# A change to a kernel

A Trainium2 kernel in raw Bass. Each change is traced through the code before it is run; then its result is given, and at the end why.

## The inputs

From the reference program:

~~~python
D_MODEL = 1024
BATCH = 1
SEQ = 256
DEPTH = 2
MEM_LEN = 256
EPS = 1e-6
N_A = DEPTH // 2
N_B = DEPTH - N_A
SSM_EXPAND = 2
D_INNER = SSM_EXPAND * D_MODEL
SSM_HEADDIM = 64
SSM_HEADS = D_INNER // SSM_HEADDIM
SSM_GROUPS = 4
SSM_HPG = SSM_HEADS // SSM_GROUPS
D_STATE = 128
D_CONV = 4
SSD_CHUNK = 256
CONV_DIM = D_INNER + 2 * SSM_GROUPS * D_STATE
IN_PROJ_DIM = D_INNER + CONV_DIM + SSM_HEADS
ATT_HEADS = 16
ATT_HEADDIM = D_MODEL // ATT_HEADS
MOBA_BLOCK = 256
MOBA_TOPK = 3
Q_CHUNK = 64
REL_BUCKETS = 32
REL_MAX_DIST = 128
MEM_HEADS = 4
MEM_HEADDIM = D_MODEL // MEM_HEADS
D_FF = -(-8 * D_MODEL // (3 * 256)) * 256
SEQ_ALIGN = 256
kernel_name = 'yoco_ssd_moba_hybrid'
_drawn_inputs = setup_inputs
def setup_inputs(seed: int = 0) -> dict:
    key = jax.random.key(seed)
    ks = jax.random.split(key, 32)
    f32 = jnp.float32
    D = D_MODEL
    def nrm(k, shape, fan_in):
        return jax.random.normal(k, shape, f32) * (fan_in ** -0.5)
    def gain(k, shape):
        return 1.0 + 0.05 * jax.random.normal(k, shape, f32)
    dt0 = jnp.exp(jax.random.uniform(ks[7], (N_A, SSM_HEADS), f32)
                  * (math.log(0.1) - math.log(0.001)) + math.log(0.001))
    dt0 = jnp.maximum(dt0, 1e-4)
    return {
        'x': jax.random.normal(ks[0], (BATCH, SEQ, D), f32),
        'mem': jax.random.normal(ks[1], (BATCH, MEM_LEN, D), f32),
        'mix_pre_g': gain(ks[2], (DEPTH, D)),
        'mix_post_g': gain(ks[3], (DEPTH, D)),
        'ssm_w_in': nrm(ks[4], (N_A, D, IN_PROJ_DIM), D),
        'ssm_conv_w': nrm(ks[5], (N_A, D_CONV, CONV_DIM), D_CONV),
        'ssm_conv_b': 0.01 * jax.random.normal(ks[6], (N_A, CONV_DIM), f32),
        'ssm_dt_bias': dt0 + jnp.log(-jnp.expm1(-dt0)),
        'ssm_a_log': jnp.log(jax.random.uniform(ks[8], (N_A, SSM_HEADS), f32, 1.0, 16.0)),
        'ssm_d': gain(ks[9], (N_A, SSM_HEADS)),
        'ssm_norm_g': gain(ks[10], (N_A, D_INNER)),
        'ssm_w_out': nrm(ks[11], (N_A, D_INNER, D), D_INNER),
        'kv_norm_g': gain(ks[12], (D,)),
        'w_kv': nrm(ks[13], (D, 2 * D), D),
        'moba_w_q': nrm(ks[14], (N_B, D, D), D),
        'moba_w_o': nrm(ks[15], (N_B, D, D), D),
        'rel_bias': 0.5 * jax.random.normal(ks[16], (REL_BUCKETS, ATT_HEADS), f32),
        'mem_norm_g': gain(ks[17], (D,)),
        'mem_pre_g': gain(ks[18], (DEPTH, D)),
        'mem_post_g': gain(ks[19], (DEPTH, D)),
        'mem_w_q': nrm(ks[20], (DEPTH, D, D), D),
        'mem_w_kv': nrm(ks[21], (DEPTH, D, 2 * D), D),
        'mem_w_o': nrm(ks[22], (DEPTH, D, D), D),
        'ffn_pre_g': gain(ks[23], (DEPTH, D)),
        'ffn_post_g': gain(ks[24], (DEPTH, D)),
        'ffn_w_gu': nrm(ks[25], (DEPTH, D, 2 * D_FF), D),
        'ffn_w_down': nrm(ks[26], (DEPTH, D_FF, D), D_FF),
    }
def setup_inputs(seed=0):
    import zlib
    import numpy as np
    out = dict(_drawn_inputs(seed))
    spreads = {}
    factors = {'ssm_conv_b': 4.614}
    for name, (base, spread) in spreads.items():
        noise = np.random.default_rng([zlib.crc32(name.encode()), seed]).standard_normal(out[name].shape)
        drawn = base * np.exp(spread * noise) if base else spread * noise
        out[name] = jnp.asarray(drawn.astype(out[name].dtype))
    for name, factor in factors.items():
        out[name] = (out[name] * factor).astype(out[name].dtype)
    return out
~~~

## The kernel

This version passes the check below. Parts that the changes do not touch are left out, as marked.

~~~python
import math
from contextlib import ExitStack
import concourse.bass as bass
from concourse import mybir
F32, F32R, BF16 = mybir.dt.float32, mybir.dt.float32r, mybir.dt.bfloat16
ALU = mybir.AluOpType
ACT = mybir.ActivationFunctionType
AX = mybir.AxisListType
P = 128
D = 1024
S = 256
ST = S // P
KD = D // P
EPS = 1e-6
DI = 2 * D
SSM_HEADS, SSM_GROUPS, NSTATE, HD = 32, 4, 128, 64
XT = DI // P
CONV = DI + 2 * SSM_GROUPS * NSTATE
CT = CONV // P
GT = XT // SSM_GROUPS
TAPS = 4
DFF = 2816
FT = DFF // P
AH = 16
MH = 4
BUCKETS, MAX_DIST = 32, 128
SLOTS = 4
UNIT = 2048
TC = UNIT // KD
MR = UNIT // D
NEG = -1e30
G_ROW, D_ROW = 32, 64
CAUS = P + S
C_ID, C_TRI, C_CAUS, C_HOT, C_END = 0, P, P + S, 2 * P + S, 2 * P + 2 * S
MOBA_UNITS = [(name, i) for i in range(D // TC) for name in ("mk", "mv")]
KIND = {"xbc": "T", "z": "T", "w_out": "M", "k0": "T", "v0": "V", "q0": "T", "wo0": "M", "gu0": "T", "down0": "M",
        "mq": "T", "mk": "T", "mv": "V", "mo": "M", "k1": "T", "v1": "V", "q1": "T", "wo1": "M", "gu1": "T", "down1": "M"}
PIECES = [
# ... lines 39 to 43 left out
LAG = 2
WARM = [10, 6]
BLAG = 1
CB_STEP = 2
SSD_FILLS = {1: ("k0", 0, 0), 3: ("k0", 0, 1), 4: ("k0", 1, 0), 6: ("k0", 1, 1), 7: ("k0", 2, 0), 9: ("k0", 2, 1),
             10: ("k0", 3, 0), 12: ("k0", 3, 1), 13: ("v0", 0, 0), 15: ("v0", 0, 1), 16: ("v0", 1, 0), 17: ("v0", 1, 1)}
U = {}
NAME_OF = []
# ... lines 52 to 55 left out
NUNITS = len(NAME_OF)
SSD_SPLITS = {}
# ... lines 58 to 60 left out
def freed_by(name, i):
    if name == "params" or name == "xbc":
        return "dve"
    if name in ("gu0", "gu1"):
        return "dve" if i % 2 else "act"
    return "act"
BANKED = [("params", 0)] + [n for n in NAME_OF if KIND[n[0]] != "M"]
V_OF = {n: v for v, n in enumerate(BANKED)}
FREED = []
# ... lines 70 to 74 left out
def reversed_last(ap):
    dims = [list(d) for d in ap.ap]
    step, n = dims[-1]
    dims[-1] = [-step, n]
    return bass.AP(ap.tensor, ap.offset + step * (n - 1), dims)
def program(nc, A, out):
    bias_rows = nc.dram_tensor("bias_rows", [AH, 3 * P], F32).ap()
    def row_tiles(w, k0, k, c0, c):
        return w[k0 * P:(k0 + k) * P, c0:c0 + c].rearrange("(k p) n -> p k n", p=P)
# ... lines 84 to 106 left out
    with ExitStack() as ctx:
        at = [16512]
        def place(name, shape, dtype, offset=None):
            size = math.prod(shape[1:]) * (2 if dtype == BF16 else 4)
            where = at[0] if offset is None else offset
            if offset is None:
                at[0] += -(-size // 32) * 32
            return nc.alloc_sbuf_tensor_at(name, shape, dtype, offset=where)
        def sem(name):
            return ctx.enter_context(nc.semaphore(name))
# ... lines 117 to 138 left out
        eps_col, one_col = small[:, 0:1], small[:, 1:2]
        phase = -(-at[0] // 128) * 128
        PHASE = 49152
# ... lines 142 to 145 left out
        xbc = place("xbc", [P, CT, S], F32, phase + 16384)
        y_lo = place("y_lo", [P, XT, S], F32R, phase)
        y_hi = place("y_hi", [P, XT, S], F32R, phase + 16384)
# ... lines 149 to 168 left out
        def shared(name, shape, dtype, offset):
            t = place(name, shape, dtype, scratch + offset)
            return t, offset + math.prod(shape[1:]) * (2 if dtype == BF16 else 4)
        conv_acc, o = shared("conv_acc", [P, 2, 2, S], F32, 0)
        xtok, o = shared("xtok", [P, 3, ST, P], F32, 0)
# ... lines 174 to 182 left out
        ysum, o = shared("ysum", [P, 2, S], F32, o)
        rs, o = shared("rs", [P, 2, S], F32, o)
# ... lines 185 to 195 left out
        bank = ctx.enter_context(nc.psum_tensor("bank", [P, 8, 512], F32))
# ... lines 197 to 226 left out
        conv_first, conv_silu = sem("conv_first"), sem("conv_silu")
        cb_mm, cb_ready = sem("cb_mm"), sem("cb_ready")
        xtok_mm, xtok_ready = sem("xtok_mm"), sem("xtok_ready")
        row_mm, decay_ready, mt_ready = sem("row_mm"), sem("decay_ready"), sem("mt_ready")
        y_mm, y_ready, ysq_ready, ssq_mm, rs_ready = sem("y_mm"), sem("y_ready"), sem("ysq_ready"), sem("ssq_mm"), sem("rs_ready")
        ysum_added = sem("ysum_added")
        yn_ready, y_hi_done, y_lo_done = sem("yn_ready"), sem("y_hi_done"), sem("y_lo_done")
        a_mm, a_neg, a_exp, a_norm = sem("a_mm"), sem("a_neg"), sem("a_exp"), sem("a_norm")
        a_turned, a_probT, a_out, a_hi, a_lo = sem("a_turned"), sem("a_probT"), sem("a_out"), sem("a_hi"), sem("a_lo")
        b_mm, b_read, b_neg, b_exp, b_norm = sem("b_mm"), sem("b_read"), sem("b_neg"), sem("b_exp"), sem("b_norm")
        b_turned, b_probT, b_out, b_hi, b_lo = sem("b_turned"), sem("b_probT"), sem("b_out"), sem("b_hi"), sem("b_lo")
        bias_loaded = sem("bias_loaded")
        h_hi, h_lo = sem("h_hi"), sem("h_lo")
        stored = sem("stored")
        class Own:
            def __init__(self, eng, s):
                self.eng, self.sem, self.n = eng, s, 0
            def mark(self, ins):
                ins.then_inc(self.sem, 1)
                self.n += 1
            def wait(self, i=0, per=0):
                self.eng.wait_ge(self.sem, self.n + i * per if per else self.n)
        TURN_GAIN = [A["mix_pre_g"][0], A["mem_norm_g"], A["mem_pre_g"][0], A["ffn_pre_g"][0],
                     A["mix_pre_g"][1], A["kv_norm_g"], A["mem_pre_g"][1], A["ffn_pre_g"][1]]
        POST_GAIN = [A["mix_post_g"][0], A["mem_post_g"][0], A["ffn_post_g"][0],
                     A["mix_post_g"][1], A["mem_post_g"][1], A["ffn_post_g"][1]]
        POST_TURN = [2, 3, 4, 6, 7, None]
        M_OF_POST = ["w_out", "wo0", "down0", "mo", "wo1", "down1"]
        def stat_col(n, t, after):
            return 4 + 4 * n + (2 * t + after if POST_TURN[n] is not None else t)
        def last_unit(name):
            return max(u for (n, _), u in U.items() if n == name)
        def units_ahead(n):
            last = last_unit(M_OF_POST[n])
            return last + (2 if last + 1 < NUNITS and NAME_OF[last + 1][0] == "gu1" else 3)
        def added(k):
            return (GT - 1) * (k // GT) + k % GT
        def every_row(row):
            return bass.AP(row.tensor, row.offset, [[0, P]] + [list(d) for d in row.ap])
        block = ctx.enter_context(nc.Block())
        @block.sync
        def _(sp):
            def load(u):
                name, i = NAME_OF[u]
                if u >= SLOTS:
                    sp.wait_ge(w_used, u - SLOTS + 1)
                src = unit_source(name, i)
                dst = raw[:, u % SLOTS, :].rearrange("p (k n) -> p k n", n=src.shape[-1])
                sp.dma_start(dst, src).then_inc(w_loaded[u % SLOTS], 16)
            for t in range(ST):
                sp.dma_start(x[:, t, :], A["x"][0, t * P:(t + 1) * P, :]).then_inc(x_loaded[t], 16)
            sp.dma_start(pre_row[:], every_row(TURN_GAIN[0])).then_inc(pre_first, 16)
            sp.dma_start(const[:, 0:P], A["consts"][:, 0:P]).then_inc(ident_loaded, 16)
            load(0)
            sp.wait_ge(par_cleared, 1)
            sp.dma_start(par_rows[0:TAPS * CT, 0, :], A["ssm_conv_w"][0].rearrange("k (c p) -> (k c) p", p=P)).then_inc(par_loaded, 16)
            sp.dma_start(par_rows[0:CT, 1, :], A["ssm_conv_b"][0].rearrange("(c p) -> c p", p=P)).then_inc(par_loaded, 16)
            sp.dma_start(par_rows[G_ROW:G_ROW + XT, 1, :], A["ssm_norm_g"][0].rearrange("(c p) -> c p", p=P)).then_inc(par_loaded, 16)
            sp.dma_start(d_pair[D_ROW:D_ROW + XT, :], A["ssm_d"][0].rearrange("(c e) -> c e", e=2)).then_inc(par_loaded, 16)
            load(1)
            sp.dma_start(const[:, P:C_HOT], A["consts"][:, P:C_HOT]).then_inc(const_loaded, 16)
# ... lines 288 to 338 left out
        def _(pe):
            ident = const[:, C_ID:C_ID + P]
            tri_ones = const[:, C_TRI:C_TRI + S]
            def product(dst, passes, first, last):
                for n, (a, b) in enumerate(passes):
                    ins = pe.matmul(dst, a, b, start=first and n == 0, stop=last and n == len(passes) - 1,
                                    skip_group_check=True)
                return ins
            def t_unit(slot, b, act_hi, act_lo, halves=range(2)):
                for c in halves:
                    for k in range(KD):
                        cols = slice(k * TC + c * P, k * TC + (c + 1) * P)
                        wh, wl = hi[:, slot, cols], lo[:, slot, cols]
                        ins = product(bank[:, b, c * S:(c + 1) * S],
                                      [(wh, act_hi[:, k, :]), (wh, act_lo[:, k, :]), (wl, act_hi[:, k, :])],
                                      k == 0, k == KD - 1)
                return ins
            def v_unit(slot, b, act_hi, act_lo, halves=range(2)):
                for t in halves:
                    for k in range(KD):
                        cols = slice(k * TC, (k + 1) * TC)
                        ah, al = act_hi[:, k, t * P:(t + 1) * P], act_lo[:, k, t * P:(t + 1) * P]
                        ins = product(bank[:, b, t * TC:(t + 1) * TC],
                                      [(ah, hi[:, slot, cols]), (ah, lo[:, slot, cols]), (al, hi[:, slot, cols])],
                                      k == 0, k == KD - 1)
                return ins
            def banked(name, i, act_hi, act_lo, free=None):
                u, v = U[(name, i)], V_OF[(name, i)]
                e, n = free or FREED[v - 2]
                pe.wait_ge(t_out[e], n)
                pe.wait_ge(w_lo_done, u + 1)
                f = t_unit if KIND[name] == "T" else v_unit
                f(u % SLOTS, v % 2, act_hi, act_lo).then_inc(w_used, 1)
            def fill(name, *units):
                for i in units:
                    banked(name, i, memT_hi, memT_lo)
            def fill_half(name, i, half):
                u, v = U[(name, i)], V_OF[(name, i)]
                if half == 0:
                    e, n = FREED[v - 2]
                    pe.wait_ge(t_out[e], n)
                    pe.wait_ge(w_lo_done, u + 1)
                f = t_unit if KIND[name] == "T" else v_unit
                ins = f(u % SLOTS, v % 2, memT_hi, memT_lo, [half])
                if half:
                    ins.then_inc(w_used, 1)
            def loop_t(name, iters, free_of_slot):
                u0, v0 = U[(name, 0)], V_OF[(name, 0)]
                for e, n in FREED[v0 - 2:v0]:
                    pe.wait_ge(t_out[e], n)
                with pe.Fori(0, iters) as i:
                    for j in range(5):
                        if j:
                            e, n = free_of_slot(j, i)
                            pe.wait_ge(t_out[e], n)
                        if j < 4:
                            pe.wait_ge(w_lo_done, i * 4 + (u0 + j + 1))
                            t_unit((u0 + j) % SLOTS, (v0 + j) % 2, actT_hi, actT_lo).then_inc(w_used, 1)
            def m_part(name, act_hi, act_lo, ready):
                n = last_unit(name) - U[(name, 0)] + 1
                steps = [(i, t) for i in range(n - 2) for t in range(ST)] + [(i, t) for t in range(ST) for i in (n - 2, n - 1)]
                for i, t in steps:
                    u = U[(name, i)]
                    if t == 0:
                        ready(i)
                        pe.wait_ge(w_lo_done, u + 1)
                    for r in range(MR):
                        k = i * MR + r
                        ah, al = act_hi[:, k, t * P:(t + 1) * P], act_lo[:, k, t * P:(t + 1) * P]
                        for half in range(2):
                            cols = slice(r * D + half * 512, r * D + half * 512 + 512)
                            wh, wl = hi[:, u % SLOTS, cols], lo[:, u % SLOTS, cols]
                            ins = product(bank[:, 4 + 2 * t + half, :], [(ah, wh), (ah, wl), (al, wh)],
                                          k == 0, k == n * MR - 1)
                    if t == ST - 1:
                        ins.then_inc(w_used, 1)
                    elif i == n - 1:
                        ins.then_inc(m_half, 1)
            def turn(k, name=None, i=0):
                if name:
                    fill(name, i)
                for t in range(ST):
                    if name and t:
                        fill_half(name, i + 1, 0)
                    pe.wait_ge(u_ready, 2 * k + t + 1)
                    for half in range(2):
                        for q in range(4):
                            c = (half * 4 + q) * P
                            ins = pe.transpose(bank[:, 4 + 2 * t + half, q * P:(q + 1) * P], ntmp[:, t, c:c + P], ident)
                        ins.then_inc(turned, 1)
                if name:
                    fill_half(name, i + 1, 1)
            def turn_done(k):
                pe.wait_ge(turn_lo, 4 * k + 4)
            def warm(n):
                with pe.Fori(0, n):
                    for _ in range(4):
                        pe.matmul(bank[:, 2, 0:S], cum3[:, 0:P], cum3[:, 0:S], start=True, stop=True, skip_group_check=True)
            pe.wait_ge(zeros_made, 1)
            warm(WARM[0])
# ... lines 439 to 446 left out
            def steps():
                pe.wait_ge(dtw_lo_done, 1)
                for k in range(KD):
                    ins = product(bank[0:SSM_HEADS, 6, 0:S],
                                  [(dtw_hi[:, k, :], actT_hi[:, k, :]), (dtw_hi[:, k, :], actT_lo[:, k, :]), (dtw_lo[:, k, :], actT_hi[:, k, :])],
                                  k == 0, k == KD - 1)
                ins.then_inc(dt_mm, 1)
            def steps_turned():
                pe.wait_ge(dt_copied, 1)
                for t in range(ST):
                    ins = pe.transpose(bank[:, 7, t * SSM_HEADS:(t + 1) * SSM_HEADS], dt_heads[0:SSM_HEADS, t * P:(t + 1) * P],
                                       ident[0:SSM_HEADS, 0:SSM_HEADS])
                ins.then_inc(dt_turned, 1)
# ... lines 460 to 467 left out
            def cumulate():
                pe.wait_ge(const_loaded, 16)
                pe.wait_ge(dt_ready, 1)
                e, n = FREED[V_OF[("xbc", CONV // TC - 1)]]
                pe.wait_ge(t_out[e], n)
                adt = adt3[:, :, 0, :]
                product(bank[:, 2, 0:32], [(tri_ones[:, 0:P], adt[:, 0, :])], True, True)
                product(bank[:, 2, 32:64], [(tri_ones[:, P:S], adt[:, 0, :]), (tri_ones[:, 0:P], adt[:, 1, :])], True, True)
                three = [adt3[:, t].rearrange("p n h -> p (n h)") for t in range(ST)]
                product(bank[0:3 * SSM_HEADS, 3, 0:S], [(three[0], tri_ones)], True, False)
                product(bank[0:3 * SSM_HEADS, 3, P:S], [(three[1], tri_ones[:, 0:P])], False, True).then_inc(cum_mm, 1)
            for i in range(DI // TC):
                banked("z", i, actT_hi, actT_lo, FREED[V_OF[("xbc", 9)]] if i < 2 else None)
                if i == 0:
                    steps()
                if i == 1:
                    steps_turned()
                if i == 3:
                    pe.wait_ge(dt_biased, 1)
                    turn(1)
                if i == 4:
                    cumulate()
                if i == 6:
                    pe.wait_ge(rows_loaded, 64)
                    pe.wait_ge(cum_ready, 1)
                    product(bank[0:AH, 2, 0:S], [(relb[:], hot[:])], True, True).then_inc(brow_mm, 1)
            turn_done(1)
            pe.wait_ge(conv_silu, CT // 2)
            def ssd_y(j):
                g = j // GT
                pe.wait_ge(mt_ready, j + 1)
                if j >= 2:
                    pe.wait_ge(y_ready, j - 1)
                for e in range(2):
                    rows = slice(e * HD, (e + 1) * HD)
                    pe.matmul(bank[rows, 3 + j % 2 * 3, 0:S], xtok[:, j % 3, 0, rows], mt[:, j % 3, e, 0:S],
                              start=True, stop=False, skip_group_check=True)
                    ins = pe.matmul(bank[rows, 3 + j % 2 * 3, P:S], xtok[:, j % 3, 1, rows], mt[:, j % 3, e, S:CAUS],
                                    start=False, stop=True, skip_group_check=True)
                ins.then_inc(y_mm, 1)
            def ssd_ssq(g):
                if g:
                    pe.wait_ge(rs_ready, g)
                pe.wait_ge(ysum_added, (GT - 1) * (g + 1))
                product(bank[:, 7, 0:S], [(tri_ones[:, P:S], ysum[:, g % 2, :])], True, True).then_inc(ssq_mm, 1)
            def ssd_cb(g):
                Bt, Ct = xbc[:, XT + g, :], xbc[:, XT + SSM_GROUPS + g, :]
                product(bank[:, 2, 0:S], [(Bt[:, 0:P], Ct)], True, True)
                product(bank[:, 2, S:CAUS], [(Bt[:, P:S], Ct[:, P:S])], True, True).then_inc(cb_mm, 1)
            pe.wait_ge(brow_ready, 1)
            ssd_cb(0)
            for j in range(XT + LAG + 2):
                if j < XT:
                    g = j // GT
                    if j == 0 or j % GT == CB_STEP + 1 and g + 1 < SSM_GROUPS:
                        pe.wait_ge(cb_ready, g + 2 if j else 1)
                    if j:
                        pe.wait_ge(xtok_ready, j)
                    for t in range(ST):
                        ins = pe.transpose(bank[:, 2, t * P:(t + 1) * P], xbc[:, j, t * P:(t + 1) * P], ident)
                    ins.then_inc(xtok_mm, 1)
                    for e in range(2):
                        h = 2 * j + e
                        if h >= 2:
                            pe.wait_ge(decay_ready, h - 1)
                        one = sel_bf[:, h:h + 1].broadcast_to([P, P])
                        row = bank[:, 4 + h % 2, 0:CAUS]
                        pe.matmul(row, one, cum3[:], start=True, stop=False, skip_group_check=True)
                        diagonal = row.rearrange("p (b n) -> p b n", n=P)[:, 0:3:2, :]
                        pe.matmul(diagonal, id_bf[:], mask_bf[:], start=False, stop=True, skip_group_check=True).then_inc(row_mm, 1)
                    if j % GT == CB_STEP and g + 1 < SSM_GROUPS:
                        pe.wait_ge(xtok_ready, j + 1)
                        ssd_cb(g + 1)
                if j > LAG + 1 and (j - LAG - 2) % GT == GT - 1:
                    ssd_ssq((j - LAG - 2) // GT)
                if j < XT:
                    if j in SSD_FILLS:
                        fill_half(*SSD_FILLS[j])
                if LAG <= j < XT + LAG:
                    ssd_y(j - LAG)
                if j >= XT and j in SSD_FILLS:
                    fill_half(*SSD_FILLS[j])
            pe.wait_ge(rs_ready, SSM_GROUPS)
            m_part("w_out", y_hi, y_lo, lambda i: pe.wait_ge(y_lo_done, i * MR // GT + 1))
            turn(2, "v0", 2)
            def memory_attention(layer):
                h0 = layer * MH
                query = f"q{layer}"
                def scores(h):
                    for name, i in ((f"k{layer}", 3), (f"v{layer}", 3), (query, h))[0 if h == 0 else 2:]:
                        e, n = FREED[V_OF[(name, i)]]
                        pe.wait_ge(t_out[e], n)
                    b = 4 + h % 2
                    if h >= 2:
                        pe.wait_ge(a_exp, h0 + h - 1)
                    for t in range(ST):
                        for kk in range(2):
                            ins = pe.matmul(bank[:, b, t * S:(t + 1) * S], qT[:, 2 * h + kk, t * P:(t + 1) * P],
                                            memK[:, 2 * h + kk, :], start=kk == 0, stop=kk == 1, skip_group_check=True)
                    ins.then_inc(a_mm, 1)
                banked(query, 0, actT_hi, actT_lo)
                for s in range(MH + 2):
                    if s + 1 < MH:
                        banked(query, s + 1, actT_hi, actT_lo)
                        scores(s)
                    if s + 2 == MH:
                        scores(MH - 1)
                    if 1 <= s <= MH:
                        h = s - 1
                        pe.wait_ge(a_norm, h0 + h + 1)
                        if h >= 2:
                            pe.wait_ge(a_probT, h0 + h - 1)
                        for m in range(ST):
                            for t in range(ST):
                                ins = pe.transpose(bank[:, 6 + h % 2, m * S + t * P:m * S + (t + 1) * P],
                                                   prob[:, h % 2, t, m * P:(m + 1) * P], ident)
                        ins.then_inc(a_turned, 1)
                    if s >= 2:
                        h = s - 2
                        pe.wait_ge(a_probT, h0 + h + 1)
                        if h >= 2:
                            pe.wait_ge(a_lo, h0 + h - 1)
                        for d in range(2):
                            for m in range(ST):
                                c = (2 * h + d) * P
                                ins = pe.matmul(bank[:, 2 + h % 2, d * S:(d + 1) * S], memV[:, m, c:c + P],
                                                probT[:, h % 2, m, :], start=m == 0, stop=m == 1, skip_group_check=True)
                        ins.then_inc(a_out, 1)
            def qkv(name):
                for i in range(4):
                    banked(name, i, actT_hi, actT_lo)
            def feed_forward(layer):
                name = f"gu{layer}"
                a0, d0 = FREED[V_OF[(name, 0)]][1] - 1, FREED[V_OF[(name, 1)]][1] - 1
                loop_t(name, 5, lambda j, i: (("act", "dve")[j % 2], i * 2 + ((a0, d0)[j % 2] + j // 2)))
                for i in (20, 21):
                    banked(name, i, actT_hi, actT_lo)
                m_part(f"down{layer}", hT_hi, hT_lo, lambda i: pe.wait_ge(h_lo, 11 * layer + i + 1))
            turn_done(2)
            memory_attention(0)
            m_part("wo0", actT_hi, actT_lo, lambda i: pe.wait_ge(a_lo, i + 1))
            turn(3, "k1", 0)
            turn_done(3)
# ... lines 611 to 619 left out
            for s in range(pairs + BLAG + 1):
# ... lines 621 to 644 left out
                if s > BLAG:
# ... lines 646 to 656 left out
                    ins.then_inc(b_out, 1)
            m_part("mo", oT_hi, oT_lo, lambda i: pe.wait_ge(b_lo, 2 * i + 2))
            turn(6, "v1", 2)
            turn_done(6)
            memory_attention(1)
            m_part("wo1", actT_hi, actT_lo, lambda i: pe.wait_ge(a_lo, MH + i + 1))
            turn(7)
            turn_done(7)
            feed_forward(1)
        @block.scalar
        def _(act):
            own = Own(act, act_step)
            done = [0]
            def hi_unit(u, i=0, per=0):
                count = 16 * (u // SLOTS + 1)
                act.wait_ge(w_loaded[u % SLOTS], i * 16 + count if per else count)
                act.activation(hi[:, u % SLOTS, :], raw[:, u % SLOTS, :], ACT.Copy).then_inc(w_hi_done, 1)
            def hi_part(u, part):
                assert u == done[0]
                cols = slice(part * UNIT // 2, (part + 1) * UNIT // 2)
                if part == 0:
                    act.wait_ge(w_loaded[u % SLOTS], 16 * (u // SLOTS + 1))
                ins = act.activation(hi[:, u % SLOTS, cols], raw[:, u % SLOTS, cols], ACT.Copy)
                if u == 0 and part == 0:
                    ins.then_inc(first_hi, 1)
                if part:
                    ins.then_inc(w_hi_done, 1)
                    done[0] += 1
            def hi_upto(u):
                while done[0] <= min(u, NUNITS - 1):
                    hi_unit(done[0])
                    done[0] += 1
            def statistic(c, t, src):
                act.activation(ntmp[:, t, :], src, ACT.Square, accum_out=stats[:, 0, c:c + 1]).then_inc(sum_ready, 1)
                act.wait_ge(sum_ready, c + 1)
                own.mark(act.activation(stats[:, 1, c:c + 1], stats[:, 0, c:c + 1], ACT.Ln, bias=eps_col, scale=1.0 / D))
                own.wait()
                act.activation(stats[:, 2, c:c + 1], stats[:, 1, c:c + 1], ACT.Exp, scale=-0.5).then_inc(stat_ready, 1)
            def turn(k, dst):
                for t in range(ST):
                    for half in range(2):
                        act.wait_ge(turned, 4 * k + 2 * t + half + 1)
                        act.activation(dst[:, half * 4:half * 4 + 4, t * P:(t + 1) * P],
                                       bank[:, 4 + 2 * t + half, :].rearrange("p (q n) -> p q n", n=P),
                                       ACT.Copy).then_inc(turn_hi, 1)
            def tiles(b):
                return bank[:, b, :].rearrange("p (c n) -> p c n", n=S)
            def copy_out(name, i):
# ... lines 705 to 713 left out
                else:
                    dst = dst[:, 2 * i:2 * i + 2, :]
                act.activation(dst, src, ACT.Copy).then_inc(t_out["act"], 1)
            def copies(name, *units):
                for i in units:
                    hi_upto(U[(name, i)] + 2)
                    copy_out(name, i)
            def m_part(name):
                hi_upto(last_unit(name) + 1)
            def norms(n):
# ... lines 724 to 748 left out
            def silu_conv(i, j):
                act.wait_ge(t_out["dve"], i * 4 + (j + 2))
                act.activation(xbc[:, bass.ds(i * 8 + 2 * j, 2), :], conv_acc[:, j % 2], ACT.Silu).then_inc(conv_silu, 1)
            with act.Fori(0, 3) as i:
                for j in range(4):
# ... lines 754 to 764 left out
            act.wait_ge(dtw_loaded, 16)
            act.activation(dtw_hi[:], dtw[:], ACT.Copy).then_inc(dtw_hi_done, 1)
            for i in range(DI // TC):
                hi_upto(U[("z", i)] + 2)
                if i == 1:
                    act.wait_ge(dt_mm, 1)
                    act.activation(dt_heads[0:SSM_HEADS, :], bank[0:SSM_HEADS, 6, 0:S], ACT.Copy).then_inc(dt_copied, 1)
                act.wait_ge(w_used, U[("z", i)] + 1)
                act.activation(z[:, 2 * i:2 * i + 2, :], tiles(V_OF[("z", i)] % 2), ACT.Silu).then_inc(t_out["act"], 1)
                if i == 2:
                    act.preload_act_table_set("natural_log_exp_and_others")
                    act.wait_ge(mem_loaded, 16)
                    for t in range(ST):
                        statistic(2 + t, t, memV[:, t, :])
                    act.wait_ge(dt_biased, 1)
                    own.mark(act.activation(dtc[:, 2], dtc[:, 1], ACT.Abs))
                    own.wait()
                    own.mark(act.activation(dtc[:, 3], dtc[:, 2], ACT.Exp, scale=-1.0))
                    own.wait()
                    act.activation(dtc[:, 4], dtc[:, 3], ACT.Ln, bias=one_col)
                    act.activation(dt_row[:, 1, :], dt_row[:, 1, :], ACT.Exp).then_inc(dt_logged, 1)
                    act.wait_ge(dt_ready, 1)
                    act.activation(dtc[:, 3], dtc[:, 4], ACT.Ln).then_inc(dt_ln, 1)
                    act.preload_act_table_set("silu_and_others")
                if i == 4:
                    turn(1, memT_hi)
                if i == 5:
                    act.wait_ge(cum_mm, 1)
                    act.activation(cum3[0:3 * SSM_HEADS, 0:S], bank[0:3 * SSM_HEADS, 3, 0:S], ACT.Copy).then_inc(cum_hi, 1)
            def copy_cb(g):
                act.wait_ge(cb_mm, g + 1)
                act.activation(cbT[:, g % 2, :], bank[:, 2, 0:CAUS], ACT.Copy).then_inc(cb_ready, 1)
            copy_cb(0)
            act.preload_act_table_set("natural_log_exp_and_others")
            for j in range(XT + LAG + 3):
                c = j - LAG
                if j < XT:
                    g = j // GT
                    act.wait_ge(xtok_mm, j + 1)
                    act.activation(xtok[:, j % 3], bank[:, 2, 0:S].rearrange("p (t n) -> p t n", n=P), ACT.Copy).then_inc(xtok_ready, 1)
                    if j >= 3:
                        act.wait_ge(y_mm, j - 2)
                    for h in (2 * j, 2 * j + 1):
                        act.wait_ge(row_mm, h + 1)
                        row, decay = bank[:, 4 + h % 2, :], mt[:, j % 3, h % 2, :]
                        act.activation(decay[:, 0:S], row[:, 0:S], ACT.Exp, bias=dtc[:, 7, 0, h:h + 1])
                        act.activation(decay[:, S:CAUS], row[:, S:CAUS], ACT.Exp, bias=dtc[:, 7, 1, h:h + 1]).then_inc(decay_ready, 1)
                    if j % GT == CB_STEP and g + 1 < SSM_GROUPS:
                        copy_cb(g + 1)
                if 1 <= c <= XT:
                    k = c - 1
                    act.wait_ge(y_ready, c)
                    if k % GT == 0:
                        if k >= 2 * GT:
                            act.wait_ge(ssq_mm, k // GT - 1)
                        square = ysum[:, k // GT % 2, :]
                    else:
                        if k > 2:
                            act.wait_ge(ysum_added, added(k - 2))
                        square = ysq[:, k % 2, :]
                    act.activation(square, z[:, k, :], ACT.Square).then_inc(ysq_ready, 1)
                if c > 1 and c % GT == 1:
                    act.wait_ge(ssq_mm, c // GT)
                    own.mark(act.activation(rs[:, 0, :], bank[:, 7, 0:S], ACT.Ln, bias=eps_col, scale=1.0 / (GT * P)))
                    own.wait()
                    act.activation(rs[:, 1, :], rs[:, 0, :], ACT.Exp, scale=-0.5).then_inc(rs_ready, 1)
                if c > 2 and c % GT == 2:
                    g = c // GT - 1
                    act.wait_ge(yn_ready, g + 1)
                    act.activation(y_hi[:, g * GT:(g + 1) * GT, :], z[:, g * GT:(g + 1) * GT, :], ACT.Copy).then_inc(y_hi_done, 1)
                if j in SSD_SPLITS:
                    hi_part(*SSD_SPLITS[j])
                if j in SSD_FILLS:
                    name, i, half = SSD_FILLS[j]
                    if half:
                        if name == "k0" and i == 0:
                            act.wait_ge(brow_stored, 16)
                        copy_out(name, i)
            m_part("w_out")
            norms(0)
            copy_out("v0", 2)
            turn(2, actT_hi)
            copy_out("v0", 3)
            def memory_attention(layer):
                copies(f"q{layer}", 0)
                for s in range(MH + 3):
                    if s + 1 < MH:
                        copies(f"q{layer}", s + 1)
                    if s < MH:
                        n, b = layer * MH + s, 4 + s % 2
                        act.wait_ge(a_neg, n + 1)
                        for t in range(ST):
                            col = 2 * s + t
                            ins = act.activation(prob[:, s % 2, t, :], bank[:, b, t * S:(t + 1) * S], ACT.Exp,
                                                 bias=mstat[:, 1, col:col + 1], scale=(D // MH) ** -0.5,
                                                 accum_out=mstat[:, 2, col:col + 1])
                        ins.then_inc(a_exp, 1)
                    if s >= 3:
                        h = s - 3
                        act.wait_ge(a_out, layer * MH + h + 1)
                        act.activation(actT_hi[:, 2 * h:2 * h + 2, :], tiles(2 + h % 2), ACT.Copy).then_inc(a_hi, 1)
                    if 1 <= s <= MH:
                        act.wait_ge(a_turned, layer * MH + s)
                        act.activation(probT[:, (s - 1) % 2], tiles(6 + (s - 1) % 2), ACT.Copy).then_inc(a_probT, 1)
            def feed_forward(layer):
                name = f"gu{layer}"
# ... lines 871 to 873 left out
                def unit(j, i, per, tile):
                    hi_unit(u0 + 2 + j, i, per)
                    act.wait_ge(w_used, i * 4 + (u0 + j + 1) if per else u0 + j + 1)
                    if j % 2 == 0:
                        act.activation(gate[:, j // 2 % 2], tiles((v0 + j) % 2), ACT.Silu).then_inc(t_out["act"], 1)
                    else:
                        act.wait_ge(t_out["dve"], i * 2 + (d0 + j // 2 + 1) if per else d0 + j // 2 + 1)
                        act.activation(hT_hi[:, tile, :], hval[:, j // 2 % 2], ACT.Copy).then_inc(h_hi, 1)
                with act.Fori(0, 5) as i:
                    for j in range(4):
# ... lines 884 to 906 left out
            for s in range(pairs + BLAG + 2):
# ... lines 908 to 920 left out
                if s > BLAG + 1:
                    p = s - BLAG - 2
                    act.wait_ge(b_out, p + 1)
                    src = reversed_last(bank[:, 2 + p % 2, 0:S].rearrange("p (t n) -> p t n", n=P))
                    act.activation(oT_hi[:, p, :].rearrange("p (t n) -> p t n", n=P), src, ACT.Copy).then_inc(b_hi, 1)
                if BLAG <= s < pairs + BLAG:
                    p = s - BLAG
                    act.wait_ge(b_turned, p + 1)
                    act.activation(scT[:, p % 2], bank[:, 6:8, 0:CAUS], ACT.Copy).then_inc(b_probT, 1)
                if s == pairs:
                    hi_upto(U[unit] + 2)
# ... lines 932 to 944 left out
        def _(dve):
            own = Own(dve, dve_step)
            done = [0]
            def lo_unit(u, i=0, per=0):
                dve.wait_ge(w_hi_done, i * 4 + (u + 1) if per else u + 1)
                s = u % SLOTS
                dve.tensor_tensor(lo[:, s, :], raw[:, s, :], hi[:, s, :].bitcast(F32), ALU.subtract).then_inc(w_lo_done, 1)
            def lo_part(u, part):
                assert u == done[0]
                cols = slice(part * UNIT // 2, (part + 1) * UNIT // 2)
                s = u % SLOTS
                if part == 0 and u:
                    dve.wait_ge(w_hi_done, u + 1)
                elif u == 0:
                    dve.wait_ge((first_hi, w_hi_done)[part], 1)
                ins = dve.tensor_tensor(lo[:, s, cols], raw[:, s, cols], hi[:, s, cols].bitcast(F32), ALU.subtract)
                if part:
                    ins.then_inc(w_lo_done, 1)
                    done[0] += 1
            def lo_upto(u):
                while done[0] <= min(u, NUNITS - 1):
                    lo_unit(done[0])
                    done[0] += 1
            def tiles(b):
                return bank[:, b, :].rearrange("p (c n) -> p c n", n=S)
            def inverse_rms(c):
                total, _, r, v, step, result = [stats[:, n, c:c + 1] for n in range(6)]
                dve.wait_ge(sum_ready, c + 1)
                own.mark(dve.tensor_scalar(v, total, -0.5 / D, -0.5 * EPS, ALU.mult, ALU.add))
                own.wait()
                dve.wait_ge(stat_ready, c + 1)
                own.mark(dve.scalar_tensor_tensor(out=step, in0=r, scalar=v, in1=r, op0=ALU.mult, op1=ALU.mult))
                own.wait()
                own.mark(dve.tensor_scalar(result, step, 1.5, r, ALU.add, ALU.mult))
                own.wait()
            def normalise(k, c, t, src, fresh=True):
                if fresh:
                    inverse_rms(c)
                if t == 0:
                    dve.wait_ge(*((pre_loaded, 16 * k) if k else (pre_first, 16)))
                dve.scalar_tensor_tensor(out=ntmp[:, t, :], in0=src[:, t, :], scalar=stats[:, 5, c:c + 1],
                                         in1=pre_row[:], op0=ALU.mult, op1=ALU.mult).then_inc(u_ready, 1)
            def turn(k, dst_hi, dst_lo):
                for t in range(ST):
                    for half in range(2):
                        dve.wait_ge(turn_hi, 4 * k + 2 * t + half + 1)
                        part = (slice(None), slice(half * 4, half * 4 + 4), slice(t * P, (t + 1) * P))
                        dve.tensor_tensor(dst_lo[part], bank[:, 4 + 2 * t + half, :].rearrange("p (q n) -> p q n", n=P),
                                          dst_hi[part].bitcast(F32), ALU.subtract).then_inc(turn_lo, 1)
            def m_part(name):
                lo_upto(last_unit(name) + 1)
            def update(n):
# ... lines 997 to 1009 left out
            def fills(name, *units):
                for i in units:
                    lo_upto(U[(name, i)] + 2)
            dve.memset(par_rows[:], 0.0).then_inc(par_cleared, 1)
            dve.memset(eps_col, EPS).then_inc(eps_made, 1)
            own.mark(dve.memset(cum3[:], 0.0))
            own.wait()
# ... lines 1017 to 1020 left out
            d_rows = slice(D_ROW, D_ROW + XT)
            dve.tensor_copy(par_rows[d_rows, 1, :].rearrange("c (e n) -> c e n", e=2), d_pair[d_rows, :].unsqueeze(2).broadcast_to([XT, 2, HD])).then_inc(consts_made, 1)
            turn(0, actT_hi, actT_lo)
            lo_part(0, 0)
# ... lines 1025 to 1028 left out
            dve.tensor_copy(gT[:], bank[:, 3, P + G_ROW:P + G_ROW + XT])
            dve.tensor_copy(dT[:], bank[:, 3, P + D_ROW:P + D_ROW + XT]).then_inc(t_out["dve"], 1)
            lo_upto(1)
            dve.wait_ge(const_loaded, 16)
# ... lines 1033 to 1039 left out
            def steps_biased():
                dve.wait_ge(dt_turned, 1)
                dve.wait_ge(rows_loaded, 64)
                own.mark(dve.memset(brows[:, S:3 * P], NEG))
                bias_row = dt_row[:, 0:1, :].broadcast_to([P, ST, SSM_HEADS])
                dt_raw = bank[:, 7, 0:ST * SSM_HEADS].rearrange("p (t h) -> p t h", t=ST)
                dve.tensor_tensor(dtc[:, 1], dt_raw, bias_row, ALU.add).then_inc(dt_biased, 1)
# ... lines 1047 to 1119 left out
            for j in range(XT + LAG + 3):
                c = j - LAG
                if j < XT:
                    g = j // GT
                    if j % GT == 0:
                        dve.wait_ge(cb_ready, g + 1)
                    dve.wait_ge(decay_ready, 2 * j + 2)
                    dve.tensor_tensor(mt[:, j % 3], mt[:, j % 3], cbT[:, g % 2:g % 2 + 1, :].broadcast_to([P, 2, CAUS]),
                                      ALU.mult).then_inc(mt_ready, 1)
                if 0 <= c < XT:
# ... lines 1130 to 1132 left out
                    own.wait()
                    dve.tensor_tensor(z[:, c, :], z[:, c, :], xbc[:, c, :], ALU.mult).then_inc(y_ready, 1)
                if c > 1 and c % GT == 1:
                    g = c // GT - 1
                    dve.wait_ge(rs_ready, g + 1)
                    dve.wait_ge(y_ready, GT * (g + 1))
                    for k in range(g * GT, (g + 1) * GT):
                        ins = dve.scalar_tensor_tensor(out=z[:, k, :], in0=z[:, k, :], scalar=gT[:, k:k + 1],
                                                       in1=rs[:, 1, :], op0=ALU.mult, op1=ALU.mult)
                    ins.then_inc(yn_ready, 1)
                if c > 2 and c % GT == 2:
                    g = c // GT - 1
                    group = slice(g * GT, (g + 1) * GT)
                    dve.wait_ge(y_hi_done, g + 1)
                    dve.tensor_tensor(y_lo[:, group, :], z[:, group, :], y_hi[:, group, :].bitcast(F32), ALU.subtract).then_inc(y_lo_done, 1)
                if j - 1 in SSD_SPLITS:
                    lo_part(*SSD_SPLITS[j - 1])
# ... lines 1150 to 1152 left out
            def memory_attention(layer):
                scale = (D // MH) ** -0.5
                fills(f"q{layer}", 0)
                for s in range(MH + 3):
                    if s + 1 < MH:
                        fills(f"q{layer}", s + 1)
                    n = layer * MH + s
                    cols = slice(2 * s, 2 * s + 2)
                    if s < MH:
                        dve.wait_ge(a_mm, n + 1)
                        own.mark(dve.tensor_reduce(mstat[:, 0, cols], tiles(4 + s % 2), AX.X, ALU.max))
                        own.wait()
                        dve.tensor_scalar(mstat[:, 1, cols], mstat[:, 0, cols], -scale, None, ALU.mult).then_inc(a_neg, 1)
                    if s < MH:
                        dve.wait_ge(a_exp, n + 1)
                        own.mark(dve.reciprocal(mstat[:, 3, cols], mstat[:, 2, cols]))
                        own.wait()
                        for t in range(ST):
                            ins = dve.tensor_scalar(prob[:, s % 2, t, :], prob[:, s % 2, t, :], mstat[:, 3, 2 * s + t:2 * s + t + 1], None, ALU.mult)
                        ins.then_inc(a_norm, 1)
                    if s >= 3:
                        h = s - 3
                        dve.wait_ge(a_hi, layer * MH + h + 1)
                        dve.tensor_tensor(actT_lo[:, 2 * h:2 * h + 2, :], tiles(2 + h % 2),
                                          actT_hi[:, 2 * h:2 * h + 2, :].bitcast(F32), ALU.subtract).then_inc(a_lo, 1)
            def feed_forward(layer):
# ... lines 1179 to 1182 left out
                def unit(j, i, per, tile):
                    lo_unit(u0 + 2 + j, i, per)
                    if j % 2:
                        b = j // 2 % 2
                        dve.wait_ge(w_used, i * 4 + (u0 + j + 1) if per else u0 + j + 1)
                        dve.wait_ge(t_out["act"], i * 2 + (a0 + j // 2 + 1) if per else a0 + j // 2 + 1)
                        dve.tensor_tensor(hval[:, b], tiles((v0 + j) % 2), gate[:, b], ALU.mult).then_inc(t_out["dve"], 1)
                        dve.wait_ge(h_hi, i * 2 + (h0 + j // 2 + 1) if per else h0 + j // 2 + 1)
                        dve.tensor_tensor(hT_lo[:, tile, :], hval[:, b], hT_hi[:, tile, :].bitcast(F32), ALU.subtract).then_inc(h_lo, 1)
                with dve.Fori(0, 5) as i:
# ... lines 1193 to 1214 left out
            for s in range(pairs + BLAG + 2):
                if s == 0:
                    dve.wait_ge(bias_loaded, 16 * AH)
                if s < pairs:
# ... lines 1219 to 1227 left out
                    own.wait()
                    dve.tensor_scalar(bstat[:, 1, :, heads], bstat[:, 0, :, heads], -1.0, None, ALU.mult).then_inc(b_neg, 1)
                if s + 1 < len(MOBA_UNITS):
                    fills(*MOBA_UNITS[s + 1])
# ... lines 1232 to 1273 left out
_INS = ["x", "mem", "mix_pre_g", "mix_post_g", "ssm_w_in", "ssm_conv_w", "ssm_conv_b", "ssm_dt_bias", "ssm_a_log",
        "ssm_d", "ssm_norm_g", "ssm_w_out", "kv_norm_g", "w_kv", "moba_w_q", "moba_w_o", "rel_bias", "mem_norm_g",
        "mem_pre_g", "mem_post_g", "mem_w_q", "mem_w_kv", "mem_w_o", "ffn_pre_g", "ffn_post_g", "ffn_w_gu", "ffn_w_down"]
def kernel(**inputs):
# ... lines 1278 to 1284 left out
    A = {}
    for name in _INS + ["consts"]:
        a = arrays[f"in_{name}_dram"]
        A[name] = nc.dram_tensor(f"in_{name}_dram", a.shape, _mybir.dt.from_np(a.dtype), kind="ExternalInput").ap()
    out = nc.dram_tensor("out_0_dram", (1, S, D), F32, kind="ExternalOutput").ap()
# ... lines 1290 to 1293 left out
~~~

## The check

Each version is built for the chip and then run in the instruction-level simulator with its race detector on. The run must end, and the outputs must be finite and agree with the reference within bounds. A version can fail by a data race, a semaphore race, a deadlock, NaN or inf, wrong values, a read of memory that it has not written, or a refusal by the build. The simulator fills memory that was never written with NaN and refuses most reads of bytes that still belong to an earlier tile. The race detector takes semaphore waits and drains, with what follows from them, as order. Queue order serves between TensorE's matmuls and transposes, except in the row-tile case below; on another engine it does not order a compute instruction's write after an earlier compute instruction's read, whatever the distance. It also counts as data races, when nothing orders them, two engines on one PSUM bank and 32-partition quadrant, reads included; two matmuls from different row tiles of one tiling mode into one bank and quadrant; and two Pool instructions in which different Q7 cores both read or both write the same 16 partitions, the cores being counted from each operand's start partition. A wait on an engine's compute instruction covers its earlier compute instructions. Most reads of SBUF or PSUM bytes last written under another tensor's name are refused, padding included.

## Change 1, to the kernel above

~~~diff
--- before.py
+++ after.py
@@ -259,6 +259,8 @@
         def units_ahead(n):
             last = last_unit(M_OF_POST[n])
             return last + (2 if last + 1 < NUNITS and NAME_OF[last + 1][0] == "gu1" else 3)
+        def ssq_bank(g):
+            return 2 if g == SSM_GROUPS - 1 else 7
         def added(k):
             return (GT - 1) * (k // GT) + k % GT
         def every_row(row):
@@ -394,7 +396,7 @@
                         if j < 4:
                             pe.wait_ge(w_lo_done, i * 4 + (u0 + j + 1))
                             t_unit((u0 + j) % SLOTS, (v0 + j) % 2, actT_hi, actT_lo).then_inc(w_used, 1)
-            def m_part(name, act_hi, act_lo, ready):
+            def m_part(name, act_hi, act_lo, ready, last_y=None):
                 n = last_unit(name) - U[(name, 0)] + 1
                 steps = [(i, t) for i in range(n - 2) for t in range(ST)] + [(i, t) for t in range(ST) for i in (n - 2, n - 1)]
                 for i, t in steps:
@@ -402,6 +404,8 @@
                     if t == 0:
                         ready(i)
                         pe.wait_ge(w_lo_done, u + 1)
+                    elif i == 0 and last_y:
+                        last_y()
                     for r in range(MR):
                         k = i * MR + r
                         ah, al = act_hi[:, k, t * P:(t + 1) * P], act_lo[:, k, t * P:(t + 1) * P]
@@ -506,25 +510,23 @@
                                     start=False, stop=True, skip_group_check=True)
                 ins.then_inc(y_mm, 1)
             def ssd_ssq(g):
-                if g:
+                if 0 < g < SSM_GROUPS - 1:
                     pe.wait_ge(rs_ready, g)
                 pe.wait_ge(ysum_added, (GT - 1) * (g + 1))
-                product(bank[:, 7, 0:S], [(tri_ones[:, P:S], ysum[:, g % 2, :])], True, True).then_inc(ssq_mm, 1)
+                product(bank[:, ssq_bank(g), 0:S], [(tri_ones[:, P:S], ysum[:, g % 2, :])], True, True).then_inc(ssq_mm, 1)
             def ssd_cb(g):
                 Bt, Ct = xbc[:, XT + g, :], xbc[:, XT + SSM_GROUPS + g, :]
                 product(bank[:, 2, 0:S], [(Bt[:, 0:P], Ct)], True, True)
                 product(bank[:, 2, S:CAUS], [(Bt[:, P:S], Ct[:, P:S])], True, True).then_inc(cb_mm, 1)
             pe.wait_ge(brow_ready, 1)
             ssd_cb(0)
-            for j in range(XT + LAG + 2):
+            for j in range(XT + LAG):
                 if j < XT:
                     g = j // GT
-                    if j == 0 or j % GT == CB_STEP + 1 and g + 1 < SSM_GROUPS:
-                        pe.wait_ge(cb_ready, g + 2 if j else 1)
                     if j:
                         pe.wait_ge(xtok_ready, j)
                     for t in range(ST):
-                        ins = pe.transpose(bank[:, 2, t * P:(t + 1) * P], xbc[:, j, t * P:(t + 1) * P], ident)
+                        ins = pe.transpose(bank[:, 7, S + t * P:S + (t + 1) * P], xbc[:, j, t * P:(t + 1) * P], ident)
                     ins.then_inc(xtok_mm, 1)
                     for e in range(2):
                         h = 2 * j + e
@@ -536,10 +538,8 @@
                         diagonal = row.rearrange("p (b n) -> p b n", n=P)[:, 0:3:2, :]
                         pe.matmul(diagonal, id_bf[:], mask_bf[:], start=False, stop=True, skip_group_check=True).then_inc(row_mm, 1)
                     if j % GT == CB_STEP and g + 1 < SSM_GROUPS:
-                        pe.wait_ge(xtok_ready, j + 1)
+                        pe.wait_ge(cb_ready, g + 1)
                         ssd_cb(g + 1)
-                if j > LAG + 1 and (j - LAG - 2) % GT == GT - 1:
-                    ssd_ssq((j - LAG - 2) // GT)
                 if j < XT:
                     if j in SSD_FILLS:
                         fill_half(*SSD_FILLS[j])
@@ -547,8 +547,15 @@
                     ssd_y(j - LAG)
                 if j >= XT and j in SSD_FILLS:
                     fill_half(*SSD_FILLS[j])
-            pe.wait_ge(rs_ready, SSM_GROUPS)
-            m_part("w_out", y_hi, y_lo, lambda i: pe.wait_ge(y_lo_done, i * MR // GT + 1))
+                if j > LAG + 1 and (j - LAG - 2) % GT == GT - 1:
+                    ssd_ssq((j - LAG - 2) // GT)
+            def w_out_ready(i):
+                if i == 0:
+                    pe.wait_ge(rs_ready, SSM_GROUPS - 1)
+                if i == 1:
+                    ssd_ssq(SSM_GROUPS - 1)
+                pe.wait_ge(y_lo_done, i * MR // GT + 1)
+            m_part("w_out", y_hi, y_lo, w_out_ready, last_y=lambda: pe.wait_ge(y_ready, XT))
             turn(2, "v0", 2)
             def memory_attention(layer):
                 h0 = layer * MH
@@ -794,14 +801,14 @@
             def copy_cb(g):
                 act.wait_ge(cb_mm, g + 1)
                 act.activation(cbT[:, g % 2, :], bank[:, 2, 0:CAUS], ACT.Copy).then_inc(cb_ready, 1)
+            act.preload_act_table_set("natural_log_exp_and_others")
             copy_cb(0)
-            act.preload_act_table_set("natural_log_exp_and_others")
             for j in range(XT + LAG + 3):
                 c = j - LAG
                 if j < XT:
                     g = j // GT
                     act.wait_ge(xtok_mm, j + 1)
-                    act.activation(xtok[:, j % 3], bank[:, 2, 0:S].rearrange("p (t n) -> p t n", n=P), ACT.Copy).then_inc(xtok_ready, 1)
+                    act.activation(xtok[:, j % 3], bank[:, 7, S:2 * S].rearrange("p (t n) -> p t n", n=P), ACT.Copy).then_inc(xtok_ready, 1)
                     if j >= 3:
                         act.wait_ge(y_mm, j - 2)
                     for h in (2 * j, 2 * j + 1):
@@ -825,7 +832,7 @@
                     act.activation(square, z[:, k, :], ACT.Square).then_inc(ysq_ready, 1)
                 if c > 1 and c % GT == 1:
                     act.wait_ge(ssq_mm, c // GT)
-                    own.mark(act.activation(rs[:, 0, :], bank[:, 7, 0:S], ACT.Ln, bias=eps_col, scale=1.0 / (GT * P)))
+                    own.mark(act.activation(rs[:, 0, :], bank[:, ssq_bank(c // GT - 1), 0:S], ACT.Ln, bias=eps_col, scale=1.0 / (GT * P)))
                     own.wait()
                     act.activation(rs[:, 1, :], rs[:, 0, :], ACT.Exp, scale=-0.5).then_inc(rs_ready, 1)
                 if c > 2 and c % GT == 2:
~~~

### Trace

1. The diff, hunk by hunk.
 - `ssq_bank(g)`: bank 2 for g = 3, bank 7 otherwise.
 - `m_part` gains `last_y`, called at i == 0, t == 1.
 - `ssd_ssq`: the `rs_ready` wait is kept only for g = 1, 2; the destination bank becomes `ssq_bank(g)`.
 - PE loop: `XT + LAG` = 18 trips instead of 20; the `cb_ready` wait before the transposes goes; the transposes go to bank 7, columns 256..511.
 - `ssd_cb(g+1)` now waits `cb_ready >= g+1` instead of `xtok_ready >= j+1`.
 - `ssd_ssq` moves behind `ssd_y`; group 3 goes into `w_out_ready(1)`; the wait `rs_ready >= 4` becomes 3, at i == 0.
 - Activation: the table preload precedes `copy_cb(0)`; xtok is read from bank 7; `Ln` reads `ssq_bank(c // GT - 1)`.

2. Constants: XT = 16, SSM_GROUPS = 4, GT = 4, LAG = 2, CB_STEP = 2. For w_out, MR = 2 and K = 16 give 8 units, so n = 8. Steps are (0,0),(0,1),(1,0),(1,1)...(5,1), then (6,0),(7,0),(6,1),(7,1). `m_part` writes banks 4, 5 for t = 0 and 6, 7 for t = 1.

3. Bank 2, `ssd_cb`. Group 0 is issued after `brow_ready`, as before. At j = 2, g = 0, PE waits `cb_ready >= 1`: ACT's `copy_cb(0)` has read bank 2. At j = 6 it waits for 2, incremented by `copy_cb(1)`, which ACT issues at its j = 2; at j = 10 it waits for 3. The previous occupant of bank 2 is then always read. cbT is double buffered: `copy_cb(2)` at ACT j = 6 overwrites cbT[0], read by DVE's mt multiplies for j = 0..3. ACT has by then waited `y_mm >= j-2` = 4 in the j = 6 trip, which PE reaches only after `mt_ready >= 4`. That covers the multiplies of j = 0..3.

4. Bank 7, transposes against xtok copies. PE at j waits `xtok_ready >= j` before transposing into columns 256..511, so the copy of j-1 is finished. The first write, at j = 0, has no xtok wait. Earlier bank 7 users: `turn(0)`, dt transposes read by DVE before `dt_biased`, and `turn(1)`, closed by `turn_done(1)`, which waits `turn_lo >= 8`. ACT's reads for that turn precede DVE's reads through `turn_hi`. These are ordered.

5. Does the ssq result in bank 7 now collide with the copies? For g = 0, `ssd_ssq` runs at PE j = 9 ((9-4)%4 == 1 is not 3; j-4 = 3 gives j = 7). So the trips are j = 7, 11, 15; 19 lies outside 18 trips, leaving group 3 for w_out. At j = 7 PE has already transposed xtok 7 into bank 7 and ACT may be copying it when the ssq matmul writes bank 7, columns 0..255. Same bank, all quadrants: the check counts that as a race unless ordered. Between them PE waits `ysum_added >= 3` and, in `ssd_y(5)`, `mt_ready >= 6` and `y_ready >= 4`. `mt_ready >= 6` covers only ACT's decay of j = 5. `ysum_added >= 3` needs the add of k = 3, after ACT's square of k = 3, c = 4, which ACT issues in its trip j = c + LAG = 6. ACT's trip 7 copy comes after that square in program order.

6. So is another chain present that reaches ACT's xtok copy of j = 7? PE's trip 7 after the transpose issues decay rows h = 14, 15, waiting `decay_ready >= 13` and 14. Those increments come from ACT trip 6 (h = 12, 13 give counts 13, 14). `fill_half` for j = 7 is `("k0", 2, 0)`, half 0: it waits `t_out` from FREED[v-2] and `w_lo_done >= u+1`. FREED[v-2] for k0 unit 2 concerns k0 unit 0, whose `copy_out` ACT issues at j = 3. `w_lo_done` follows DVE's `lo_part`, scheduled by SSD_SPLITS, whose lines are left out; unit u of k0-2 is prepared at an unseen trip. For the order to hold, that split would have to come from ACT trip 7 or later.

7. Test that possibility. DVE's `lo_part(*SSD_SPLITS[j-1])` runs one trip after the ACT split. If the w_lo_done of k0-2 came from ACT's trip 7, PE would wait in its own trip 7 for DVE trip 8. DVE trip 8 needs `decay_ready >= 18`, which needs `row_mm` of PE trip 8, after the fill: deadlock, since in DVE's trip 8 the mt multiply precedes `lo_part`. Hence in the passing code that split was ACT trip 6 or earlier, and the fill orders nothing in trip 7.

8. The exact position of the `ysum_added` add is left out. If DVE makes the add, could it add k = 3 only in a trip at or after one that waits on ACT trip 7? `added(k)` counts three per group. The printed DVE trip j waits `decay_ready >= 2j+2`, before the y work of c = j-2. ACT's square of k = c-1 is issued in trip j = k+3, that is 6 for k = 3. The add follows it: if it sits in DVE's trip with c = 5, j = 7, DVE first waits `decay_ready >= 16`, which ACT increments in its trip 7 after the xtok copy of j = 7. If the add sits at c = 4, j = 6, no such wait precedes it.

9. Locating the add. ACT's square k = 3 needs `y_ready >= 4`, from DVE trip j = 5 (c = 3). ACT's `Ln` for g = 0 runs at c = 5, trip 7, waiting `ssq_mm >= 1`. In the old code, `ssd_ssq(0)` was issued in PE trip 7 after the rows, so an add in DVE trip 7 ahead of the y work was satisfiable: there it needs only rows of trip 7, issued earlier. Lines 1150 to 1152, after the SSD loop's splits, hold three lines, plausibly the end of the loop or fills. Lines 1130 to 1132 sit under `if 0 <= c < XT`, so an add there would stop at c = 15, yet k = 15 must also be added. The add of k = 15 therefore lies elsewhere, perhaps in 1150 to 1152 at the end of a trip, with c reaching 18. Which trip is not shown.

10. The old code bears on this too: its ssq in trip 7 wrote bank 7 while ACT only read it in `Ln`, so it gives no hint. The move of `ssd_ssq` behind `ssd_y` does not itself add a wait beyond `mt_ready >= 6`. The hidden add decides. A DVE add whose ACT square is issued in ACT trip 6, after ACT's decay of j = 6, naturally falls in DVE trip 7 or at the end of trip 6.

11. The reverse hazard: ACT's `Ln` reads bank 7 in trip 7, while PE trip 8 transposes into it. PE waits `xtok_ready >= 8`, given before the `Ln`. `rs_ready` is not waited before that transpose. ACT trip 7 issues xtok copy, decays, square, then `Ln`.ACT's program order puts the copy that raises `xtok_ready` to 8 ahead of the `Ln`, so the wait covers earlier instructions only.

12. The trip by hand: PE ends trip 7 with the ssq matmul into bank 7, columns 0..255, incrementing `ssq_mm` to 1. ACT's `Ln` (c = 5) waits `ssq_mm >= 1` and starts reading those columns. PE's next instructions are trip 8's: the condition `if j: pe.wait_ge(xtok_ready, j)`, already met, then two transposes into bank 7, columns 256..511. No `rs_ready` wait lies between; the first is in `ssd_ssq(1)` at trip 11. The columns are disjoint, but bank and quadrants are the same, and the Trainium skill's PSUM page says that a collision goes by bank × quadrant, not by address. The same pair recurs at trips 11/12. This finding needs none of the left-out lines, unlike steps 5 to 10.

13. Remaining places. After trip 15, no transposes follow. Group 3 in bank 2: the last `copy_cb(3)` is at ACT trip 10; the later `fill_half` writes only banks v % 2. `ssd_ssq(3)` waits for `ysum_added >= 12`; `rs_ready >= 3` precedes `m_part`'s bank 7 write. The `last_y` wait `y_ready >= 16` covers bank 6's read for j = 15 before (0,1) writes banks 6 and 7; (0,0) writes banks 4 and 5, whose last decay readers precede `mt_ready >= 16`. Operands remain legal: fp32 transposes into PSUM.

14. Weighing: the pair `Ln` read of bank 7 against the transposes of j = 8 is unordered on every schedule, and arrives in the middle of the SSD loop, before any value reaches the output. The race between the xtok copy of j = 7 and the ssq matmul is possible but rests on hidden lines. No deadlock appears in the moved waits. The forecast is a data race on PSUM bank 7.

Verdict before the run: it fails with a data race (chance of passing: 6 in 100).

### Result

The version failed with a data race.

~~~text
PsumBankConflict: PSUM bank conflict (core 0): PE WRITE(bank) and the earlier Activation READ(bank) both use PSUM bank 7, partitions 0-31, and nothing orders them: the earlier instruction is Activation instruction #144 and engine PE is only synchronized with Activation instructions through #142.
Prior Instruction I-5831 : ACT Activation wait:S[xtok_mm]>=8 out=[dt.float32@xtok_95_set+256:[[768, 128], [1, 256]]] in=[dt.float32@bank_set+3840:[[4096, 128], [1, 256]], 0, 1, 0] func=ActivationFunctionType.Copy  update:S[xtok_ready]++1
Current Instruction I-1471 :  PE Matmult wait:S[ysum_added]>=3 out=[dt.float32@bank_set+3584:[[4096, 128], [1, 256]]] in=[dt.float32@ysum_104_set:[[512, 128], [1, 256]], dt.float32@const_62_set+256:[[512, 128], [1, 128]]] start_tensor_calc=True stop_tensor_calc=True tile_size=(128, 128) tile_position=(0, 0)  update:S[ssq_mm]++1
~~~

## Trying a fix

Step 5 found it: the Matmult waiting `ysum_added` >= 3 is `ssd_ssq(0)`, while the Activation copy waiting `xtok_mm` >= 8 reads trip 7's transposes in bank 7. PE's order ends at Activation #142, before copy #144. Separate banks also remove step 12's `Ln` collision.

~~~diff
--- before.py
+++ after.py
@@ -261,5 +261,5 @@
             return last + (2 if last + 1 < NUNITS and NAME_OF[last + 1][0] == "gu1" else 3)
         def ssq_bank(g):
-            return 2 if g == SSM_GROUPS - 1 else 7
+            return 2
         def added(k):
             return (GT - 1) * (k // GT) + k % GT
~~~

Bank 7 then holds only transposes. In bank 2, `ssd_ssq` for groups 0 and 1 follows `copy_cb(2)` and `copy_cb(3)` through the squares behind `ysum_added`, and `ssd_cb(3)` in trip 10 follows the first `Ln` through `xtok_ready` >= 10. Later groups have the `rs_ready` waits. No wait is added. The remaining risk is a fault hidden by the first, such as a deadlock from `ssd_ssq(3)` standing behind the first `w_out` unit, whose split is likely early enough. Chance of passing: 85 in 100.

The patched version passed the check.

The run confirms that moving the `ssd_ssq` of groups 0 to 2 to bank 2, where group 3's already was, cures the fault, with no wait added; the patched version was not run on a chip. The try's "Bank 7 then holds only transposes" is true only inside the SSD loop: `m_part` writes the bank afterwards. The forecast's order behind `copy_cb(2)` and `copy_cb(3)` leans on the left-out `ysum_added` add. The patch gives up the split of sums between banks 7 and 2, and `ssq_bank(g)` no longer uses `g`. Waits on `xtok_ready` before `ssd_ssq` and on `rs_ready` before the transposes of trips 8 and 12 would also order bank 7; that form was not run.

## Why change 1 failed

The deciding rule is the check's and the Trainium skill's PSUM page: conflicts go by bank and quadrant, so disjoint columns do not help. Before the change the transposes and their copies used bank 2 and the sums bank 7, so this pair never shared a bank. A chip would be harmed too if the accesses overlap: that page gives a collision error and wrong reads. No run here shows whether they overlap on a chip.

The trace in hindsight. The outcome was reached by another pair than the one the forecast ranked first. Step 12 decided on ACT's `Ln` read against the transposes of trip 8; the code bears that race out, but the run stopped earlier, so it is not run. The reported pair is step 5's, ranked in step 14 as merely "possible".

Step 10 is false in "does not itself add a wait beyond `mt_ready >= 6`": `ssd_y(5)` also waits `y_ready` >= 4, as step 5 says. Step 5's "runs at PE j = 9" is false; it is j = 7, corrected in its own bracket. Step 6's "would have to come from ACT trip 7 or later" is false, and so step 7's "the fill orders nothing in trip 7" does not follow: a split in ACT trip 6 puts `lo_part` in DVE trip 7, behind `decay_ready` >= 16, which ACT raises after the j = 7 copy. The message shows that the fill's waits do not reach that copy.

Steps 6, 8, 9 and 10 lean on left-out lines. Steps 8, 9 and 10 also weigh the `ysum_added` add as one of DVE's, which no printed line shows. The message settles their doubt: `ysum_added` >= 3 does not cover the j = 7 copy. The patched version lacks step 12's race, since `Ln` reads bank 2, and its pass shows no deadlock in the moved waits, as step 14 expected.

To carry over. When a change moves an access into a PSUM bank that other instructions use, list every read and write of that bank by the different engines and find a wait, or a chain of waits, that orders each pair of two engines sharing a 32-partition quadrant, disjoint columns included.
